# A change to a kernel

A Trainium2 kernel in raw Bass. Each change is traced through the code before it is run; then its result is given, and at the end why.

## The inputs

From the reference program:

~~~python
D_MODEL = 1024
BATCH = 1
SEQ = 1024
DEPTH = 2
DEC_BATCH = 1
DEC_SEQ = 64
PAST_LEN = 1024
CHUNK = 64
D_MIX = D_MODEL
A_WIDTH = D_MIX // 2
A_BLOCKS = 8
A_BLOCK_W = A_WIDTH // A_BLOCKS
CONV_W = 4
LRU_C = 8.0
B_HEAD_DIM = 64
B_WIDTH = D_MIX // 4
B_HEADS = B_WIDTH // B_HEAD_DIM
IDX_HEADS = 8
IDX_DIM = 32
TOPK_MAX = 256
C_HALF = 32
C_HEAD_DIM = 2 * C_HALF
C_WIDTH = D_MIX // 4
C_HEADS = C_WIDTH // C_HEAD_DIM
Q_BLOCK = 128
EPS = 1e-6
IN_SIZES = (A_WIDTH, A_WIDTH, B_WIDTH, B_WIDTH, B_WIDTH, B_WIDTH, IDX_HEADS * IDX_DIM, IDX_DIM, IDX_HEADS,
            C_WIDTH, C_WIDTH, C_WIDTH, C_WIDTH)
D_IN = sum(IN_SIZES)
kernel_name = 'hybrid_rglru_dsa_diffattn_stream_step'
~~~

The reference program's inputs, by name, type and shape:

~~~text
x_prompt: float32 [1, 1024, 1024]
x_sample: float32 [1, 64, 1024]
cache_a_conv: float32 [2, 1, 3, 512]
state_a_h: float32 [2, 1, 512]
cache_b_k: float32 [2, 1, 1024, 4, 64]
cache_b_v: float32 [2, 1, 1024, 4, 64]
cache_b_kidx: float32 [2, 1, 1024, 32]
cache_c_k: float32 [2, 1, 1024, 4, 64]
cache_c_v: float32 [2, 1, 1024, 4, 64]
norm_pre: float32 [2, 1024]
norm_post: float32 [2, 1024]
w_in: float32 [2, 1024, 3368]
w_out: float32 [2, 1024, 1024]
a_conv_w: float32 [2, 4, 512]
a_conv_b: float32 [2, 512]
a_rg_w: float32 [2, 8, 64, 64]
a_rg_b: float32 [2, 512]
a_in_w: float32 [2, 8, 64, 64]
a_in_b: float32 [2, 512]
a_lambda: float32 [2, 512]
c_lam_q1: float32 [2, 32]
c_lam_k1: float32 [2, 32]
c_lam_q2: float32 [2, 32]
c_lam_k2: float32 [2, 32]
c_subln: float32 [2, 64]
~~~

## The kernel

This version passes the check below. Parts that the changes do not touch are left out, as marked.

~~~python
import concourse.bass as bass
from concourse import mybir
from contextlib import ExitStack
DEPTH = 2
P = 128
DM = 1024
KT = DM // P
NPR, NSA = 1024, 64
N = NPR + NSA
NT = 9
SAMPLE = NT - 1
PAST = 1024
AW = 512
AJ = AW // P
TAPS = 4
AXW = (TAPS - 1) + NPR + (TAPS - 1) + NSA
ACW = AXW - (TAPS - 1)
AS0 = NPR + TAPS - 1
HB, DB = 4, 64
HC, DC = 4, 64
CHALF = 32
HI, DI = 8, 32
TOPK = 256
EPS = 1e-6
LRU_C = 8.0
BW = 256
UW = 256
BANK = 512
LOWEST = -3.4028234663852886e38
MASKED = -1e30
UNITS = ["iq", "ik", "ax0", "ax1", "cq", "bq", "ag0", "ag1", "ck", "bk", "cv", "bg", "cg", "bv"]
RING = 2
C_CONVW, C_CONVB, C_RB, C_IB, C_LAM, C_BUF, C_H0 = 0, 16, 20, 24, 28, 32, 44
C_GPRE, C_INIT, C_LAMV, C_SUB = 48, 56, 58, 58 + 4 * CHALF
C_N = C_SUB + DC
def rows(t):
    return P if t < SAMPLE else NSA
def width(t):
    return P * (t + 1) if t < SAMPLE else PAST + NSA
def pieces(w):
    return [(c, min(BANK, w - c)) for c in range(0, w, BANK)]
def even_pieces(w):
    n = -(-w // BANK)
    return [(w // n * i, BANK * i, w // n) for i in range(n)]
TOKENS = [(0, 384), (384, 384), (768, 320)]
FBANKS = 4
GATE = [(0, 364), (364, 364), (728, 363)]
TMG = {u: [(0, 2), (2, 4), (4, 6), (6, 8), (8, 9)] for u in UNITS[10:13]}
TMG[UNITS[13]] = [(0, 2), (2, 4), (4, 5), (5, 6), (6, 7), (7, 8), (8, 9)]
GATES_AT = [3, 6, 9, 12]
ROOT_AT = 16
SCORED = [t for t in range(NT) if width(t) > TOPK]
# ... lines 53 to 56 left out
SCW = _at
IXW = SCW // 2 + N
ORDER = [7, SAMPLE, 6, 0, 1, 2, 3, 4, 5]
BITS = 31
SPLITS = [6, 2, BITS - 8]
SHARED = 10
ACT_TILES = [6, 7, SAMPLE]
DVE_TILES = [t for t in SCORED if t not in ACT_TILES]
ND = len(DVE_TILES)
NS = len(SCORED)
COUNTS_AT = [0, 0, 1, 2, 2, 3, 4, 4, 5, 6]
FIRST_PROJ = 0
QUOTA = {0: (2, 3), 1: (2, 2), 2: (2, 2), 3: (3, 2), 4: (2, 2), 5: (2, 2), 6: (2, 1)}
YTR = 2
NARROW_MIX = (1, 3)
LATE, NEXT_LATE = ORDER[-1], ORDER[-2]
EARLY_X = [[0, 1, 2], [t for t in range(3, NT) if t not in ORDER[-2:]]]
NARROW_END = 7
FIRST_X = 3
EARLY_LOWS = 4
ROWS_AT = {-1: [("tm", "bv", 2), ("tm", "bv", 3)], 0: [("tm", "bv", 4)], 1: [("tm", "bv", 5), ("tm", "bv", 6)]}
LAST_ROWS = sum(ROWS_AT.values(), [])
def units_of(t, kind):
    return 2 if t == SAMPLE else 4
ATT = [(t, kind, h) for t in ORDER for kind in "CB" for h in range(units_of(t, kind))]
NTH = [ORDER.index(t) for t, _, _ in ATT]
FIRST = [NTH.index(n) for n in range(NT)] + [len(ATT)]
FIRST_B = [FIRST[n] + units_of(ORDER[n], "C") for n in range(NT)]
def maps_of(i):
    t, kind, _ = ATT[i]
    return 2 if kind == "C" else 1
def paired(i):
    return i == 0 or (i < len(ATT) and maps_of(i) == maps_of(i - 1) == 2)
def last_map(n, kind):
    i = (FIRST_B[n] if kind == "C" else FIRST[n + 1]) - 1
    return ("qk", i, maps_of(i) - 1)
def proj_steps(t):
    return KT if t == SAMPLE else 2 * KT
def mix_place(n):
    return 1 if n in NARROW_MIX else 2 if n == NT - 1 else 0
def same_place(n):
    return [m for m in range(n) if mix_place(m) == mix_place(n)]
# ... lines 99 to 106 left out
    def scores(i):
        if not begun[0] <= i < len(units):
            return []
        begun[0] = i + 1
        return [[("qk", i, m)] + ([("qk2", i, m)] if units[i][0] == SAMPLE else []) + [("exp", i, m)]
                for m in range(maps_of(i))]
# ... lines 113 to 188 left out
    def mm(u, s, p):
        return [("mm", u, s, p, k) for k in range(KT)]
    def between(products, at):
        new = []
        for k, product in enumerate(products):
            new += [("xt", at[k])] if k in at else []
            new.append(product)
        return new
# ... lines 197 to 202 left out
    def after_piece(done):
        new = []
        for late, parts in enumerate(((0,), (1,), (2,))):
            if done - late in GATES_AT:
                j = GATES_AT.index(done - late)
                new += [("ga", j, g, p) for p in parts for g in range(2)]
        if done == ROOT_AT:
            new.append(("root",))
        return new
# ... lines 212 to 241 left out
KPIECES = [(u, s, p) for u in ("ck", "bk") for s in range(2) for p in range(len(TOKENS))]
STAGE = 384
def moved(n):
    return sum(4 if u == "ck" else 2 for k, (u, _, _) in enumerate(KPIECES[:n]) if k % 2 == n % 2)
def put(n):
    return sum(4 if u == "ck" else 1 for k, (u, _, _) in enumerate(KPIECES[:n]) if k % 2 == n % 2)
STEPS = schedule()
FRONT = front()
STACKED = [n for n in range(NT) if ORDER[n] != SAMPLE]
PAD_C_AT = [FIRST_B[n] if ORDER[n] != SAMPLE else FIRST[n] + 1 for n in range(NT - 1)] + [None]
MAPS = [s for s in STEPS if s[0] == "qk"]
SLOT = {k: n for n, k in enumerate(MAPS)}
RINGJOB = {k: n for n, k in enumerate([("fm",) + s[1:4] if s[0] == "mm" else s for s in FRONT + LAST_ROWS
                                       if s[0] in ("ga", "tm") or (s[0] == "mm" and s[4] == 0)])}
RINGBANK = {k: 2 + k[2] % 2 if k[:2] == ("tm", "bv") else (n + 2) % FBANKS for k, n in RINGJOB.items()}
RINGNTH = {k: sum(RINGBANK[j] == RINGBANK[k] for j in list(RINGJOB)[:n]) for k, n in RINGJOB.items()}
RINGLAST = [max((k for k in RINGJOB if RINGBANK[k] == b), key=RINGJOB.get) for b in range(FBANKS)]
XJOB = {k: n for n, k in enumerate([s for s in FRONT if s[0] in ("xt", "iw", "iqs", "ix", "ixr")])}
UNIT_END = {u: ("fm", u, 1, 2) for u in UNITS[:10]} | {u: ("tm", u, len(TMG[u]) - 1) for u in UNITS[10:]}
UNIT_END["ik"] = ("fm", "ik", 0, 1)
IKW = N // 4
TJOB = {k: n for n, k in enumerate([s for s in STEPS if s[0] in ("tr", "ytr")])}
def halves_of(i):
    return 0 if maps_of(i) == 1 else 2 if width(ATT[i][0]) > BANK else 1
COMBINED = [0 if maps_of(i) == 1 else sum(halves_of(k) for k in range(i)) + 1 for i in range(len(ATT))]
def groups_of(i):
    return -(-(-(-width(ATT[i][0]) // P)) // 4)
def build(nc, x0, w_in, acst, gate_w, npost, w_out, ckT, kidxT, vcache,
          y, o_k, o_ik, o_v, o_conv, o_h):
    f32, bf16, i32, u16 = mybir.dt.float32, mybir.dt.bfloat16, mybir.dt.int32, mybir.dt.uint16
    ALU = mybir.AluOpType
    ACT = mybir.ActivationFunctionType
    X = mybir.AxisListType.X
    ctx = ExitStack()
    with ctx:
        f32r = mybir.dt.float32r
        room = [nc.sbuf_base]
        def region(name, cols):
            at = (room[0] + 31) // 32 * 32
            room[0] = at + 4 * cols
            return nc.alloc_sbuf_tensor_at(name, [P, cols], f32, offset=at), at
        def rounded(name, cols, at):
            return nc.alloc_sbuf_tensor_at(name, [P, cols], f32r, offset=at)
        def sb(name, cols, dt=f32):
            at = (room[0] + 31) // 32 * 32
            room[0] = at + cols * (2 if dt == bf16 else 4)
            return nc.alloc_sbuf_tensor_at(name, [P, cols], dt, offset=at)
# ... lines 289 to 342 left out
        qb = [rounded("qb_" + b, 4 * P, at)[:, :].rearrange("p (g c n) -> p g c n", g=2, c=2)
              for b, at in (("hi", at_xn + 4 * KT * DM), ("lo", at_w + 4 * 3904))]
        kraw_st = [r_q1[:, b * STAGE:(b + 1) * STAGE] for b in range(2)]
        klo_st = [rounded("klo%d" % b, STAGE, at_q0 + 4 * b * STAGE) for b in range(2)]
        gpost = r_ix[:, SCW // 2:SCW // 2 + DM]
        xres = r_sc[:, 4 * N:4 * N + DM]
        qsc = r_res[:, 0:4 * NSA].rearrange("p (c g n) -> p c g n", c=2, g=2)
        qsb = r_res[:, 8 * NSA:12 * NSA].rearrange("p (c h n) -> p c h n", c=2, h=2)
# ... lines 351 to 361 left out
        ysq = r_w[:, 2 * NT * P:2 * NT * P + DC]
        mixsq = r_w[:, :].bitcast(bf16)[:, 2 * (2 * NT * P + 1024 + DC):2 * (2 * NT * P + 1024 + DC) + DM]
        mixsq2 = mixsq.rearrange("p (s b) -> p s b", s=2)
        wg = r_res[:, :].rearrange("p (j g n) -> p j g n", j=AJ, g=2)
        res = r_res
        res2, gpost2 = (a[:, :].rearrange("p (s b) -> p s b", s=2) for a in (r_res, gpost))
        ssx, rsx = sm[:, 0:NT], sm[:, 16:16 + NT]
        iw = sm[:, 32:32 + NT * HI].rearrange("p (t h) -> p t h", t=NT)
# ... lines 370 to 378 left out
        msc, rsc = sm[:, 168:172], sm[:, 172:176]
        sso, rso, sso2 = sm[:, 176:178], sm[:, 178:180], sm[:, 180:181]
        hl = sm[:, 184:192].rearrange("p (j g) -> p j g", j=AJ)
        cvl = sm[:, 192:216].rearrange("p (j g c) -> p j g c", j=AJ, g=2)
# ... lines 383 to 389 left out
        ps = ctx.enter_context(nc.psum_tensor("ps", [P, 8 * BANK], f32))
        slot_ap = [ps[:, 0:3 * BANK], ps[:, 3 * BANK:6 * BANK]]
        tbank = ps[:, 6 * BANK:7 * BANK]
        obank = ps[:, 7 * BANK:7 * BANK + 2 * DC]
        banks = ps[:, :].rearrange("p (s b) -> p s b", b=BANK)
        mixbs = [banks[:, 2:4, :], banks[:, 4:6, :], banks[:, 0:2, :]]
        SEMS = []
        def sem(name):
            s = ctx.enter_context(nc.semaphore(name))
            SEMS.append(s)
            return s
# ... lines 401 to 407 left out
        o_filled, o_drained = sem("o_filled"), sem("o_drained")
        mix_filled, mix_drained = sem("mix_filled"), sem("mix_drained")
        x_in = [sem("x_in%d" % t) for t in range(NT)]
        cst_in, wg_zero, wg_in = sem("cst_in"), sem("wg_zero"), sem("wg_in")
# ... lines 412 to 418 left out
        dve_step, pool_step = sem("dve_step"), sem("pool_step")
# ... lines 420 to 423 left out
        qc_in, qb_in = sem("qc_in"), sem("qb_in")
        qs_ready, qp_zero = sem("qs_ready"), sem("qp_zero")
        kraw_ready, klo_ready, ksn_ready = sem("kraw_ready"), sem("klo_ready"), sem("ksn_ready")
        k_stored = [sem("k_stored0"), sem("k_stored1")]
        klo_in = [sem("klo_in0"), sem("klo_in1")]
        decay_done, gx_done = sem("decay_done"), sem("gx_done")
        m2_ready, root_ready = sem("m2_ready"), sem("root_ready")
        u_ready, h_ready, ya_ready = sem("u_ready"), sem("h_ready"), sem("ya_ready")
        hl_ready = sem("hl_ready")
        sel_ready = sem("sel_ready")
        cand_ready, act_counted = sem("cand_ready"), sem("act_counted")
        lam_s, lam_e, lam_ready = sem("lam_s"), sem("lam_e"), sem("lam_ready")
        negm_ready, comb_ready = sem("negm_ready"), sem("comb_ready")
        yh_ready, y_ready = sem("yh_ready"), sem("y_ready")
        yT_ready = sem("yT_ready")
        sso_ready, rso_ready, res_ready = sem("sso_ready"), sem("rso_ready"), sem("res_ready")
        xres_in, half_out = sem("xres_in"), sem("half_out")
        cst_next, w_next = sem("cst_next"), sem("w_next")
        end_filled, end_scaled, end_ready = sem("end_filled"), sem("end_scaled"), sem("end_ready")
        carry_sso, carry_rso, carry_mix = sem("carry_sso"), sem("carry_rso"), sem("carry_mix")
        carry_res, carry_stored = sem("carry_res"), sem("carry_stored")
        kc_in, gpost_in = sem("kc_in"), sem("gpost_in")
        wo_in, wo_in2 = sem("wo_in"), sem("wo_in2")
        stored, y_stored, ik_stored = sem("stored"), sem("y_stored"), sem("ik_stored")
        setup = ctx.enter_context(nc.semaphore("setup"))
        bits_made = ctx.enter_context(nc.semaphore("bits_made"))
        diag_made = ctx.enter_context(nc.semaphore("diag_made"))
        with nc.Block() as block:
            @block.sync
            def _(sp):
                for t in range(FIRST_X):
                    sp.dma_start(xt[t][:, :], x0[P * t:P * (t + 1), :]).then_inc(x_in[t], 16)
                    if t == 1:
                        sp.dma_start(cst[:, :], acst[0]).then_inc(cst_in, 16)
                sp.dma_start(ring[0], w_in[0, 0]).then_inc(w_ready[0], 16)
            @block.scalar
            def _(act):
                act.wait_ge(setup, 3)
                nc.scalar.activation(sm[64:P, 200:201], chunk[64:P, 0:1], ACT.Square)
# ... lines 463 to 486 left out
            def _(pool):
# ... lines 488 to 499 left out
                for h in range(2):
                    nc.gpsimd.tensor_copy(diag2[0:NSA, NSA * h:NSA * (h + 1)], diagm[0:NSA, 0:NSA])
        def on_slot(key, w=3 * BANK, r=P):
            slot = slot_ap[SLOT[key] % 2][0:r, :]
            if ATT[key[1]][0] != SAMPLE and SLOT[key] % 2:
                slot = slot[:, BANK:] if width(ATT[key[1]][0]) > BANK else ps[0:r, BANK:2 * BANK]
            return slot[:, 0:min(w, slot.shape[1])]
        def wait_filled(eng, key):
            n = SLOT[key]
            eng.wait_ge(filled[n % 2], n // 2 + 1)
        def wait_drained(eng, key):
            n = SLOT[key]
            eng.wait_ge(drained[n % 2], n // 2 + 1)
        def drains(ins, key):
            return ins.then_inc(drained[SLOT[key] % 2], 1)
        def on_ring(key, w=BANK, r=P):
            b = RINGBANK[key]
            return ps[0:r, BANK * b:BANK * b + w]
        def wait_ring_filled(eng, key):
            eng.wait_ge(ring_filled[RINGBANK[key]], RINGNTH[key] + 1)
        def wait_ring_drained(eng, key):
            eng.wait_ge(ring_drained[RINGBANK[key]], RINGNTH[key] + 1)
        def drains_ring(ins, key):
            return ins.then_inc(ring_drained[RINGBANK[key]], 1)
        def wait_unit(eng, u, s):
            for p in range(len(TOKENS)):
                wait_ring_drained(eng, ("fm", u, s, p))
        def on_x(key, w=2 * BANK, r=P):
            b = FBANKS + 2 * (XJOB[key] % 2)
            return ps[0:r, BANK * b:BANK * b + w]
        def wait_x_filled(eng, key):
            n = XJOB[key]
            eng.wait_ge(x_filled[n % 2], n // 2 + 1)
        def wait_x_drained(eng, key):
            n = XJOB[key]
            eng.wait_ge(x_drained[n % 2], n // 2 + 1)
        def drains_x(ins, key):
            return ins.then_inc(x_drained[XJOB[key] % 2], 1)
        def tokens_ready(eng):
            for key in RINGLAST:
                wait_ring_drained(eng, key)
        def sample_v(kt, kind, h):
            n = 2 * DB
            col = (0 if kind == "B" else BW) + n * h
            if kt < PAST // P:
                return vc[:, kt, col:col + n], P
            col = {"B": 0, "C": 2}[kind] * BW + n * h
            return vg[0:NSA, SAMPLE, col:col + n], NSA
# ... lines 548 to 578 left out
        def divide(dve, i, link):
# ... lines 580 to 597 left out
            if kind == "C":
                both = 4 // units_of(t, kind)
                for g in range(both):
# ... lines 601 to 604 left out
                    vec.scalar_tensor_tensor(ysq[0:r, :], yg, 1.0 / DC, yg, ALU.mult, ALU.mult,
                                             accum_out=msc[0:r, hg:hg + 1]).then_inc(yh_ready, 1)
        for layer in range(DEPTH):
            x_from = y if layer else x0
# ... lines 609 to 612 left out
            with nc.Block() as block:
                @block.sync
                def _(sp):
                    def load_next(t):
                        r0 = P * t
                        sp.dma_start(xt[t][0:rows(t), :], y[r0:r0 + rows(t), :]).then_inc(x_in[t], 16)
                    def load_unit(u):
                        if u >= RING:
                            wait_ring_filled(sp, UNIT_END[UNITS[u - RING]])
                        if UNITS[u] in ("cq", "ck"):
                            to, at = (a.rearrange("p k (s q d) -> p (k s) q d", s=2, q=4)
                                      for a in (ring[u % RING], w_in[layer, u]))
                            for q in range(4):
                                sp.dma_start(to[:, :, q, :], at[:, :, 2 * (q % 2) + q // 2, :])\
                                  .then_inc(w_ready[u % RING], 16)
                            return
                        sp.dma_start(ring[u % RING], w_in[layer, u]).then_inc(w_ready[u % RING], 16)
                    if has_prev:
                        load_unit(1)
                        r0 = P * LATE
                        sp.wait_ge(carry_res, 1)
                        sp.dma_start(y[r0:r0 + P, :], res[:, :]).then_inc(carry_stored, 16)
                    else:
                        for t in range(FIRST_X, NT):
# ... lines 637 to 677 left out
                    def cross_c(n):
                        r = rows(ORDER[n])
                        sp.wait_ge(qc_lo, 2 * STACKED.index(n) + 2)
                        for half in qc:
                            for q in range(4):
                                g, p0 = q % 2, CHALF * q
                                p1 = CHALF * (q + 1 - 2 * g)
                                sp.dma_start(half[p1:p1 + CHALF, g, :, 0:r].bitcast(f32),
                                             half[p0:p0 + CHALF, g, :, 0:r].bitcast(f32)).then_inc(qc_in, 16)
                    def cross_b(n):
                        r = rows(ORDER[n])
                        for half, ready in zip(qb, (qb_hi, qb_lo)):
                            sp.wait_ge(ready, 2 * STACKED.index(n) + 2)
                            for g in range(2):
                                sp.dma_start(half[DB * (1 - g):DB * (2 - g), g, :, 0:r].bitcast(f32),
                                             half[DB * g:DB * (g + 1), g, :, 0:r].bitcast(f32)).then_inc(qb_in, 16)
# ... lines 694 to 717 left out
                    def finish(n):
                        t = ORDER[n]
                        r, r0 = rows(t), P * t
                        if n >= 1:
                            sp.wait_ge(res_ready, n)
                        sp.dma_start(xres[0:r, :], x_from[r0:r0 + r, :]).then_inc(xres_in, 16)
                    def store(n):
                        t = ORDER[n]
                        r, r0 = rows(t), P * t
                        sp.wait_ge(res_ready, n + 1)
                        sp.dma_start(y[r0:r0 + r, :], res[0:r, :]).then_inc(y_stored, 16)
                    if has_prev:
                        sp.wait_ge(carry_stored, 16)
# ... lines 731 to 733 left out
                    for s in STEPS:
# ... lines 735 to 746 left out
                        elif s[0] == "rows" and s not in deferred:
                            if s == ended:
                                r0 = P * LATE
                                sp.wait_ge(res_ready, NT)
                                sp.dma_start(y[r0:r0 + P, 0:BANK], res[:, 0:BANK]).then_inc(y_stored, 16)
                                sp.wait_ge(end_ready, 1)
                                sp.dma_start(y[r0:r0 + P, BANK:DM], res[:, BANK:DM]).then_inc(y_stored, 16)
                                continue
                            store(s[1])
# ... lines 756 to 766 left out
                    if has_next:
                        sp.wait_ge(w_next, 16)
                        sp.wait_ge(cst_next, 16)
                        sp.wait_ge(xres_in, 16 * NT)
                    sp.wait_ge(y_stored, 16 * (NT - len(deferred) // 2 + (0 if has_next else 1)))
                    sp.wait_ge(stored, 16 * 6)
                    sp.wait_ge(ik_stored, 16)
                @block.gpsimd
                def _(pool):
                    steps = [0]
                    def link(ins):
                        steps[0] += 1
                        ins.then_inc(pool_step, 1)
                        pool.wait_ge(pool_step, steps[0])
                    def root_x(t, n):
                        r = rows(t)
                        pool.wait_ge(ss_ready, n)
                        link(nc.gpsimd.tensor_scalar(rsx[0:r, t:t + 1], ssx[0:r, t:t + 1], 1.0 / DM, EPS,
                                                     ALU.mult, ALU.add))
                        nc.gpsimd.tensor_tensor(rsx[0:r, t:t + 1], rsx[0:r, t:t + 1], mhalf[0:r, 0:1],
                                                ALU.pow).then_inc(rs_ready, 1)
                    if has_prev:
# ... lines 789 to 793 left out
                        pool.wait_ge(carry_mix, 1)
                        nc.gpsimd.tensor_tensor(res[:, :], res[:, :], xres[:, :], ALU.add).then_inc(carry_res, 1)
                        root_x(LATE, 1)
                        pool.wait_ge(carry_stored, 16)
# ... lines 798 to 910 left out
                    for s in STEPS:
# ... lines 912 to 940 left out
                            if has_next and s[1] == len(ATT) - 1:
                                for k, tt in enumerate(EARLY_X[0]):
                                    root_x(tt, base + k + 1)
                        elif s[0] == "square":
                            n = s[1]
                            r = rows(ORDER[n])
                            b = n % 2
                            pool.wait_ge(sso_ready, n + 1)
                            if ORDER[n] == SAMPLE or (n == NT - 1 and not has_next):
                                link(nc.gpsimd.tensor_tensor(sso[0:r, b:b + 1], sso[0:r, b:b + 1], sso2[0:r, :], ALU.add))
                            link(nc.gpsimd.tensor_scalar(rso[0:r, b:b + 1], sso[0:r, b:b + 1], 1.0 / DM, EPS,
                                                         ALU.mult, ALU.add))
                            nc.gpsimd.tensor_tensor(rso[0:r, b:b + 1], rso[0:r, b:b + 1], mhalf[0:r, 0:1],
                                                    ALU.pow).then_inc(rso_ready, 1)
                        elif s[0] == "rows":
                            n = s[1]
                            r = rows(ORDER[n])
                            if s == ended:
                                pool.wait_ge(end_scaled, 1)
                                pool.wait_ge(xres_in, 16 * NT)
                                nc.gpsimd.tensor_tensor(res[:, 0:BANK], res[:, 0:BANK], xres[:, 0:BANK], ALU.add)\
                                  .then_inc(res_ready, 1)
                                continue
                            pool.wait_ge(mix_drained, n + 1)
                            pool.wait_ge(xres_in, 16 * (n + 1))
                            nc.gpsimd.tensor_tensor(res[0:r, :], res[0:r, :], xres[0:r, :], ALU.add)\
                              .then_inc(res_ready, 1)
                            if has_next and n == NT - 2:
                                for k, tt in enumerate(EARLY_X[1] + [NEXT_LATE]):
                                    root_x(tt, base + len(EARLY_X[0]) + k + 1)
                @block.scalar
                def _(act):
                    def square_x(t, n, src):
                        r = rows(t)
                        if n > 1:
                            act.wait_ge(ss_ready, n - 1)
                        nc.scalar.activation(xsq[0:r, :], src[0:r, :], ACT.Square,
                                             accum_out=ssx[0:r, t:t + 1]).then_inc(ss_ready, 1)
                    if has_prev:
                        b = (NT - 1) % 2
                        nc.scalar.activation(xsq.rearrange("p (s b) -> p s b", s=2), mixbs[mix_place(NT - 1)], ACT.Square,
                                             accum_out=sso[:, b:b + 1]).then_inc(carry_sso, 1)
                    else:
                        for t in range(NT):
# ... lines 985 to 989 left out
                    act.wait_ge(sp_e, 1)
                    nc.scalar.activation(spt[:, 1, :], spt[:, 0, :], ACT.Exp, scale=-1.0).then_inc(sp_e, 1)
                    if has_prev:
                        act.wait_ge(carry_res, 1)
                        act.wait_ge(carry_sso, 1)
                        square_x(LATE, 1, res)
                    def evac_fm(u, s, p):
                        key = ("fm", u, s, p)
# ... lines 998 to 1044 left out
                        else:
                            scale = {"cq": CHALF ** -0.5, "bq": DB ** -0.5}.get(u, 1.0)
                            ins = nc.scalar.activation(qk[:, QK0[u] + s, c0:c0 + cn], src, ACT.Copy, scale=scale)
                        drains_ring(ins, key)
                    def weights_out():
                        key = ("iw",)
                        wait_x_filled(act, key)
                        nc.scalar.activation(sm[:, 32:32 + SAMPLE * HI], on_x(key, SAMPLE * HI), ACT.Copy)
                        drains_x(nc.scalar.activation(sm[0:NSA, 32 + SAMPLE * HI:32 + NT * HI],
                                                      on_x(key, NT * HI)[0:NSA, SAMPLE * HI:NT * HI], ACT.Copy), key)
                    def stack_out(t, half):
                        key = ("iqs", t, half)
                        r = rows(t)
                        wait_x_filled(act, key)
                        if t in SCORED[2:] and half == 0:
                            wait_x_filled(act, ("ix", SCORED[SCORED.index(t) - 2], HI - 1))
                        src = on_x(key).rearrange("p (g n) -> p g n", g=2)[:, :, 0:2 * r]\
                            .rearrange("p g (c n) -> p g c n", c=2)
                        drains_x(nc.scalar.activation(iqs4[SCORED.index(t) % 2][:, 2 * half:2 * half + 2, :, 0:r], src,
                                                      ACT.Copy), key)
                    def relu_out(key, n):
                        wait_x_filled(act, key)
                        if n >= 2:
                            act.wait_ge(rl_used, n - 1)
                        scale = (DI ** -0.5) * (HI ** -0.5)
                        if key == ("ixr",):
                            drains_x(nc.scalar.activation(rl[n % 2][0:NSA, 0:HI * NSA], on_x(key, HI * NSA, NSA),
                                                          ACT.Relu, scale=scale), key)
                            return
                        t = key[1]
                        r, w = rows(t), min(width(t), PAST)
                        pcs = even_pieces(w)
                        cn = pcs[0][2]
                        src = on_x(key, 2 * BANK, r).rearrange("p (b n) -> p b n", b=2)[:, 0:len(pcs), 0:cn]
                        dst = rl[n % 2][0:r, 0:w].rearrange("p (b n) -> p b n", b=len(pcs))
                        drains_x(nc.scalar.activation(dst, src, ACT.Relu, scale=scale), key)
                    def gate_out(j, g, p):
# ... lines 1082 to 1102 left out
                        act.wait_ge(cvl_done, j + 1)
                        nc.scalar.activation(ax[j][:, 0:ACW], tw[b], ACT.Exp, scale=nsp8[:, j:j + 1]).then_inc(ez_ready, 1)
                        act.wait_ge(ez_ready, j + 1)
                        nc.scalar.activation(tw[b], tw[b], ACT.Tanh, scale=sp4[:, j:j + 1]).then_inc(tanh_ready, 1)
                    def rows_out(u, g):
                        key = ("tm", u, g)
# ... lines 1109 to 1124 left out
                    def count_out(b):
                        act.wait_ge(cand_ready, b + 1)
                        for t in ACT_TILES:
                            c, r = SCORED.index(t), rows(t)
                            nc.scalar.activation(unsel[t][0:r, :], sc[t][0:r, :], ACT.Sign, scale=-1.0,
                                                 bias=cb.bitcast(f32)[0:r, c:c + 1],
                                                 accum_out=cnt[0:r, c:c + 1]).then_inc(act_counted, 1)
                    n = 0
                    for s in FRONT:
                        if s[0] == "mm" and s[4] == KT - 1:
                            evac_fm(s[1], s[2], s[3])
                        elif s[0] == "root":
                            act.wait_ge(m2_ready, AJ)
                            nc.scalar.activation(tall, tall, ACT.Sqrt, scale=-1.0).then_inc(root_ready, 1)
                        elif s[0] == "iw":
                            weights_out()
# ... lines 1141 to 1153 left out
                    for s in STEPS:
                        if s in deferred:
                            continue
                        if s[0] == "exp":
# ... lines 1158 to 1164 left out
                            ins = nc.scalar.activation(ex[2 * (i % 2) + m][0:r, 0:w], on_slot(("qk", i, m), w, r), ACT.Exp,
                                                       bias=negm[0:r, c:c + 1], accum_out=den[0:r, c:c + 1])
                            drains(ins, ("qk", i, m))
                            nmap += 1
# ... lines 1169 to 1182 left out
                        elif s == ("rows", NT - 2):
                            if has_next:
                                for k, tt in enumerate(EARLY_X[1]):
                                    act.wait_ge(x_in[tt], 16 if has_prev else 32)
                                    square_x(tt, base + len(EARLY_X[0]) + k + 1, xt[tt])
                                act.wait_ge(res_ready, NT - 1)
                                square_x(NEXT_LATE, base + NT - 1, res)
                        elif s == ("div", len(ATT) - 1) and has_next:
                            for k, tt in enumerate(EARLY_X[0]):
                                act.wait_ge(x_in[tt], 16 if has_prev else 32)
                                square_x(tt, base + k + 1, xt[tt])
                        elif s[0] == "square":
                            n = s[1]
                            r = rows(ORDER[n])
                            halves = n == NT - 1 and not has_next
                            if not halves:
                                act.wait_ge(mix_filled, n + 1)
                            mixb = mixbs[mix_place(n)]
                            if n >= 1:
                                act.wait_ge(sso_ready, n)
                            if n >= 2:
                                act.wait_ge(rso_ready, n - 1)
                            if halves:
                                act.wait_ge(end_filled, 1)
                                nc.scalar.activation(mixsq2[:, 0, :], mixb[:, 0, :], ACT.Square,
                                                     accum_out=sso2[:, :])
                                act.wait_ge(mix_filled, n + 1)
                                nc.scalar.activation(mixsq2[:, 1, :], mixb[:, 1, :], ACT.Square,
                                                     accum_out=sso[:, n % 2:n % 2 + 1]).then_inc(sso_ready, 1)
                                continue
                            if ORDER[n] == SAMPLE:
                                act.wait_ge(y_stored, 16 * n)
                                nc.scalar.activation(res2[0:r, 1, :], mixb[NSA:P, 1, :], ACT.Copy).then_inc(half_out, 1)
                                nc.scalar.activation(mixsq2[0:r, 0, :], mixb[0:r, 0, :], ACT.Square,
                                                     accum_out=sso[0:r, n % 2:n % 2 + 1])
                                act.wait_ge(half_out, 1)
                                nc.scalar.activation(mixsq2[0:r, 1, :], res2[0:r, 1, :], ACT.Square,
                                                     accum_out=sso2[0:r, :]).then_inc(sso_ready, 1)
                                continue
                            nc.scalar.activation(mixsq2[0:r, :, :], mixb[0:r, :, :], ACT.Square,
                                                 accum_out=sso[0:r, n % 2:n % 2 + 1]).then_inc(sso_ready, 1)
                @block.vector
                def _(dve):
                    steps = [0]
                    def link(ins):
                        steps[0] += 1
                        ins.then_inc(dve_step, 1)
                        dve.wait_ge(dve_step, steps[0])
# ... lines 1231 to 1241 left out
                    def scale_x(t, n, src):
                        r = rows(t)
                        dve.wait_ge(rs_ready, n)
                        vec.tensor_scalar(xt[t][0:r, :], src[0:r, :], rsx[0:r, t:t + 1], None,
                                          ALU.mult).then_inc(xs_ready, 1)
                    if not has_prev:
                        scale_x(0, 1, xt[0])
                    for t in range(NT):
                        if not has_prev and t + 1 < 3:
                            scale_x(t + 1, t + 2, xt[t + 1])
                        if has_prev and t == 3:
                            b = (NT - 1) % 2
                            dve.wait_ge(carry_rso, 1)
                            vec.scalar_tensor_tensor(res2[:, :, :], mixbs[mix_place(NT - 1)], rso[:, b:b + 1],
                                                     gpost2[:, :, :], ALU.mult, ALU.mult).then_inc(carry_mix, 1)
                        if has_prev and t == LATE:
                            scale_x(LATE, 1, res)
                        r = rows(t)
                        key = ("xt", t)
                        wait_x_filled(dve, key)
                        src = on_x(key, DM).rearrange("p (k n) -> p k n", k=KT)[:, :, 0:r]
                        g = cst[:, C_GPRE:C_GPRE + KT].unsqueeze(2).to_broadcast([P, KT, r])
                        drains_x(vec.tensor_tensor(xnT[:, :, P * t:P * t + r], src, g, ALU.mult), key)
# ... lines 1265 to 1355 left out
                    def count(bound, tiles, op=ALU.is_ge):
                        for t in tiles:
                            c = SCORED.index(t)
                            b = bound if isinstance(bound, float) else bound[0:rows(t), c:c + 1]
                            ins = vec.tensor_scalar(unsel[t][0:rows(t), :], sc[t][0:rows(t), :], b, None,
                                                    op, ALU.add, accum_out=cnt[0:rows(t), c:c + 1])
                        return ins
# ... lines 1363 to 1375 left out
                    def search(first, rounds):
                        for b in range(first, first + rounds):
                            link(count(cb.bitcast(f32), SCORED))
                            link(vec.tensor_scalar(kb, cnt, float(TOPK), float(2 ** (BITS - 1 - b)),
                                                   ALU.is_lt, ALU.mult))
                            if b + 1 < BITS:
                                link(vec.scalar_tensor_tensor(cb, kb, bits[:, b + 1:b + 2], cb,
                                                              ALU.bitwise_or, ALU.bitwise_xor))
                            else:
                                link(vec.tensor_tensor(cb, cb, kb, ALU.bitwise_xor))
# ... lines 1386 to 1450 left out
                    for c, t in enumerate(SCORED):
                        r, w = rows(t), width(t)
                        ins = vec.tensor_scalar(unsel[t][0:r, :], sc[t][0:r, :], thr[0:r, c:c + 1], None,
                                                ALU.is_gt, ALU.add, accum_out=cnt[0:r, c:c + 1])
                    link(ins)
                    link(vec.tensor_scalar(need, cnt, -1.0, float(TOPK), ALU.mult, ALU.add))
# ... lines 1457 to 1470 left out
                    for s in STEPS:
# ... lines 1472 to 1478 left out
                                wait_drained(dve, MAPS[nmap - 4])
                            vec.tensor_reduce(negm[0:r, c:c + 1], on_slot(s, w, r), X, ALU.max, negate=True)\
                               .then_inc(negm_ready, 1)
                            nmap += 1
                        elif s[0] == "tr":
                            if ATT[s[1]][1] == "B":
                                evac_pT(dve, vec.tensor_copy, s[1], s[2])
                        elif s[0] == "comb":
                            combine(dve, link, s[1], first[s[1]])
                        elif s[0] == "div":
                            divide(dve, s[1], link)
                            if has_next and s[1] == len(ATT) - 1:
                                for k, tt in enumerate(EARLY_X[0]):
                                    scale_x(tt, base + k + 1, xt[tt])
                        elif s[0] == "rows" and s not in deferred:
                            n = s[1]
                            r = rows(ORDER[n])
                            mixb = mixbs[mix_place(n)]
                            dve.wait_ge(rso_ready, n + 1)
                            if n == 0:
                                dve.wait_ge(gpost_in, 16)
                            else:
                                dve.wait_ge(y_stored, 16 * n)
                            if s == ended:
                                scale = rso[:, n % 2:n % 2 + 1]
                                vec.scalar_tensor_tensor(res2[:, 0, :], mixb[:, 0, :], scale, gpost2[:, 0, :],
                                                         ALU.mult, ALU.mult).then_inc(end_scaled, 1)
                                link(vec.scalar_tensor_tensor(res2[:, 1, :], mixb[:, 1, :], scale, gpost2[:, 1, :],
                                                              ALU.mult, ALU.mult))
                                dve.wait_ge(xres_in, 16 * NT)
                                vec.tensor_tensor(res[:, BANK:DM], res[:, BANK:DM], xres[:, BANK:DM], ALU.add)\
                                   .then_inc(end_ready, 1)
                                continue
                            if ORDER[n] == SAMPLE:
                                for j, src in enumerate((mixb[0:r, 0, :], res2[0:r, 1, :])):
                                    ins = vec.scalar_tensor_tensor(res2[0:r, j, :], src, rso[0:r, n % 2:n % 2 + 1],
                                                                   gpost2[0:r, j, :], ALU.mult, ALU.mult)
                                ins.then_inc(mix_drained, 1)
                                continue
                            vec.scalar_tensor_tensor(res2[0:r, :, :], mixb[0:r, :, :],
                                                            rso[0:r, n % 2:n % 2 + 1], gpost2[0:r, :, :],
                                                     ALU.mult, ALU.mult).then_inc(mix_drained, 1)
                            if has_next and n == NT - 2:
                                for k, tt in enumerate(EARLY_X[1]):
                                    scale_x(tt, base + len(EARLY_X[0]) + k + 1, xt[tt])
                                scale_x(NEXT_LATE, base + NT - 1, res)
                @block.tensor
                def _(pe):
                    def wait_free(key):
                        n = SLOT[key]
                        if n >= 2:
                            pe.wait_ge(drained[n % 2], n // 2)
                    def fills(ins, key):
                        ins.then_inc(filled[SLOT[key] % 2], 1)
                    def wait_ring_free(key):
                        if RINGNTH[key]:
                            pe.wait_ge(ring_drained[RINGBANK[key]], RINGNTH[key])
                        elif has_prev and RINGBANK[key] < 2:
                            pe.wait_ge(carry_mix, 1)
                    def fills_ring(ins, key):
                        ins.then_inc(ring_filled[RINGBANK[key]], 1)
                    def wait_x_free(key):
                        n = XJOB[key]
                        if n >= 2:
                            pe.wait_ge(x_drained[n % 2], n // 2)
                    def fills_x(ins, key):
                        ins.then_inc(x_filled[XJOB[key] % 2], 1)
                    def transpose_x(t):
                        r = rows(t)
                        key = ("xt", t)
                        wait_x_free(key)
                        if not has_prev:
                            pe.wait_ge(xs_ready, t + 1)
                        elif t == LATE:
                            pe.wait_ge(xs_ready, 1)
                        for k in range(KT):
                            ins = nc.tensor.transpose(on_x(key)[:, P * k:P * k + r], xt[t][0:r, P * k:P * (k + 1)],
                                                      ident[0:r, 0:r])
                        fills_x(ins, key)
                    def unit_in(u):
                        n = UNITS.index(u)
                        loaded = [1 + 3 * (v in ("cq", "ck")) for v in UNITS[n % RING:n + 1:RING]]
                        if has_prev and n % RING == 0:
                            loaded = loaded[1:]
                        if loaded:
                            pe.wait_ge(w_ready[n % RING], 16 * sum(loaded))
                        return ring[n % RING]
# ... lines 1566 to 1592 left out
                    def head_weights():
                        key = ("iw",)
                        for p in range(2):
                            wait_ring_drained(pe, ("fm", "ik", 0, p))
                        wait_x_free(key)
                        for t in range(NT):
                            ins = nc.tensor.transpose(on_x(key)[0:rows(t), HI * t:HI * (t + 1)],
                                                      iwT[:, P * t:P * t + rows(t)], ident[0:HI, 0:HI])
                        fills_x(ins, key)
                    def stack(t, half):
                        key = ("iqs", t, half)
                        r = rows(t)
                        wait_x_free(key)
                        for g in (2 * half, 2 * half + 1):
                            rg = slice(DI * g, DI * (g + 1))
                            b0 = BANK * (g % 2)
                            for n, m in enumerate((selh, sell)):
                                ins = nc.tensor.matmul(on_x(key)[:, b0:b0 + 2 * r], m[rg, :],
                                                       iq3[n][rg, :, P * t:P * t + r], start=(n == 0), stop=(n == 1))
                        fills_x(ins, key)
                    def index(t, h):
                        key = ("ix", t, h)
                        if h == 0:
                            wait_x_drained(pe, ("iqs", t, 0))
                            wait_x_drained(pe, ("iqs", t, 1))
                        wait_x_free(key)
                        q = iqs4[SCORED.index(t) % 2][:, h % 4, h // 4, :]
                        keys = iks if t < SAMPLE else ikcs
                        for c0, b0, cn in even_pieces(min(width(t), PAST)):
                            ins = nc.tensor.matmul(on_x(key)[:, b0:b0 + cn], q, keys[:, c0:c0 + cn], start=True, stop=True)
                        fills_x(ins, key)
                    def index_rest():
                        key = ("ixr",)
                        wait_x_free(key)
                        for h in range(HI):
                            q = iqs4[SCORED.index(SAMPLE) % 2][:, h % 4, h // 4, :]
                            ins = nc.tensor.matmul(on_x(key)[:, NSA * h:NSA * (h + 1)], q, iks[:, NPR:N],
                                                   start=True, stop=True)
                        fills_x(ins, key)
# ... lines 1632 to 1699 left out
                    for s in STEPS:
# ... lines 1701 to 1813 left out
                        elif s[0] == "proj":
# ... lines 1815 to 1845 left out
                            if part == proj_steps(t) - 1:
                                ins.then_inc(mix_filled, 1)
                            elif n == NT - 1 and part == KT - 1 and not has_next:
                                ins.then_inc(end_filled, 1)
            nums = sorted(s.num for s in SEMS)
            nc.sync.sem_clear(range(nums[0], nums[-1] + 1))
            nc.all_engine_barrier()
def kernel(x_prompt, x_sample, cache_a_conv, state_a_h, cache_b_k, cache_b_v, cache_b_kidx, cache_c_k, cache_c_v,
# ... lines 1854 to 1859 left out
    L = DEPTH
# ... lines 1861 to 1868 left out
    def cols(name):
        a, n = col[name]
        return w[..., a:a + n]
# ... lines 1872 to 1879 left out
    def channels(a, n):
        return np.asarray(a).reshape(L, n, AJ, P).transpose(0, 3, 1, 2)
# ... lines 1882 to 1893 left out
    def heads_first(a):
        return np.asarray(a).reshape(L, PAST, 2, P).transpose(0, 3, 2, 1)
# ... lines 1896 to 1911 left out
    args = [nc.dram_tensor(n, a.shape, mybir.dt.float32, kind="ExternalInput").ap() for n, a in arrays.items()]
    args += [nc.dram_tensor(n, s, mybir.dt.float32, kind="ExternalOutput").ap() for n, s in outs.items()]
# ... lines 1914 to 1922 left out
    def group(g):
        s = slice(0, NPR) if g == 0 else slice(NPR, N)
        return [c(o_conv[g]), c(o_h[g]), c(o_k[0][:, None, s]), c(o_v[0][:, None, s]), c(o_ik[:, None, s]),
                c(o_k[1][:, None, s]), c(o_v[1][:, None, s])]
    return tuple([c(y[None, 0:NPR]), c(y[None, NPR:N])] + group(0) + group(1))
~~~

## The check

Each version is built for the chip and then run in the instruction-level simulator with its race detector on. The run must end, and the outputs must be finite and agree with the reference within bounds. A version can fail by a data race, a semaphore race, a deadlock, NaN or inf, wrong values, a read of memory that it has not written, or a refusal by the build. The simulator fills memory that was never written with NaN and refuses most reads of bytes that still belong to an earlier tile. The race detector takes semaphore waits and drains, with what follows from them, as order. Queue order serves between TensorE's matmuls and transposes, except in the row-tile case below; on another engine it does not order a compute instruction's write after an earlier compute instruction's read, whatever the distance. It also counts as data races, when nothing orders them, two engines on one PSUM bank and 32-partition quadrant, reads included; two matmuls from different row tiles of one tiling mode into one bank and quadrant; and two Pool instructions in which different Q7 cores both read or both write the same 16 partitions, the cores being counted from each operand's start partition. A wait on an engine's compute instruction covers its earlier compute instructions. Most reads of SBUF or PSUM bytes last written under another tensor's name are refused, padding included.

## Change 1, to the kernel above

~~~diff
--- before.py
+++ after.py
@@ -439,7 +439,7 @@
         sso_ready, rso_ready, res_ready = sem("sso_ready"), sem("rso_ready"), sem("res_ready")
         xres_in, half_out = sem("xres_in"), sem("half_out")
         cst_next, w_next = sem("cst_next"), sem("w_next")
-        end_filled, end_scaled, end_ready = sem("end_filled"), sem("end_scaled"), sem("end_ready")
+        end_filled, end_ready = sem("end_filled"), sem("end_ready")
         carry_sso, carry_rso, carry_mix = sem("carry_sso"), sem("carry_rso"), sem("carry_mix")
         carry_res, carry_stored = sem("carry_res"), sem("carry_stored")
         kc_in, gpost_in = sem("kc_in"), sem("gpost_in")
@@ -956,10 +956,6 @@
                             n = s[1]
                             r = rows(ORDER[n])
                             if s == ended:
-                                pool.wait_ge(end_scaled, 1)
-                                pool.wait_ge(xres_in, 16 * NT)
-                                nc.gpsimd.tensor_tensor(res[:, 0:BANK], res[:, 0:BANK], xres[:, 0:BANK], ALU.add)\
-                                  .then_inc(res_ready, 1)
                                 continue
                             pool.wait_ge(mix_drained, n + 1)
                             pool.wait_ge(xres_in, 16 * (n + 1))
@@ -1494,20 +1490,24 @@
                             n = s[1]
                             r = rows(ORDER[n])
                             mixb = mixbs[mix_place(n)]
-                            dve.wait_ge(rso_ready, n + 1)
+                            if s != ended:
+                                dve.wait_ge(rso_ready, n + 1)
                             if n == 0:
                                 dve.wait_ge(gpost_in, 16)
                             else:
                                 dve.wait_ge(y_stored, 16 * n)
                             if s == ended:
                                 scale = rso[:, n % 2:n % 2 + 1]
-                                vec.scalar_tensor_tensor(res2[:, 0, :], mixb[:, 0, :], scale, gpost2[:, 0, :],
-                                                         ALU.mult, ALU.mult).then_inc(end_scaled, 1)
-                                link(vec.scalar_tensor_tensor(res2[:, 1, :], mixb[:, 1, :], scale, gpost2[:, 1, :],
-                                                              ALU.mult, ALU.mult))
+                                dve.wait_ge(end_filled, 1)
+                                link(vec.tensor_tensor(res2[:, 0, :], mixb[:, 0, :], gpost2[:, 0, :], ALU.mult))
+                                dve.wait_ge(mix_filled, n + 1)
+                                link(vec.tensor_tensor(res2[:, 1, :], mixb[:, 1, :], gpost2[:, 1, :], ALU.mult))
                                 dve.wait_ge(xres_in, 16 * NT)
-                                vec.tensor_tensor(res[:, BANK:DM], res[:, BANK:DM], xres[:, BANK:DM], ALU.add)\
-                                   .then_inc(end_ready, 1)
+                                dve.wait_ge(rso_ready, n + 1)
+                                vec.scalar_tensor_tensor(res[:, 0:BANK], res[:, 0:BANK], scale, xres[:, 0:BANK],
+                                                         ALU.mult, ALU.add).then_inc(res_ready, 1)
+                                vec.scalar_tensor_tensor(res[:, BANK:DM], res[:, BANK:DM], scale, xres[:, BANK:DM],
+                                                         ALU.mult, ALU.add).then_inc(end_ready, 1)
                                 continue
                             if ORDER[n] == SAMPLE:
                                 for j, src in enumerate((mixb[0:r, 0, :], res2[0:r, 1, :])):
~~~

### Trace

1. The diff, hunk by hunk.
- Hunk 1 drops the semaphore `end_scaled` from `SEMS`; `end_filled` and `end_ready` stay.
- Hunk 2 removes Pool's work in `if s == ended:`. It had two waits (`end_scaled` 1, `xres_in` 16 * NT), one add on `res[:, 0:BANK]`, and one `res_ready` increment.
- Hunk 3 moves the final tile's tail onto the Vector engine. `rso_ready` is waited for late, and `end_filled` 1 and `mix_filled` n + 1 are new waits. Two `tensor_tensor` multiplies read `mixb` banks and `gpost2` and write `res2`. Two `scalar_tensor_tensor` then read `res`, `rso` and `xres` and write `res`, giving `res_ready` and `end_ready`.

2. Where does the tail run? The definition of `ended` is left out. The branch uses `xres_in` 16 * NT and `LATE`'s rows, and the ACT counterpart is `halves = n == NT - 1 and not has_next`. So it is n = 8 in layer 1. `mix_place(8)`: 8 is not in `NARROW_MIX` (1, 3), and n == NT - 1, so it is 2. `mixbs[2]` is `banks[:, 0:2, :]`, hence `mixb[:, 0, :]` is PSUM bank 0 and `mixb[:, 1, :]` is bank 1. `ORDER[8]` is 5, so all 128 partitions are in use.

3. Does the removed semaphore leave a dangling user? The printed uses are Pool's wait and the Vector increment, both deleted. `sem_clear` ranges over the numbers of the remaining semaphores. Nothing printed names `end_scaled` any more, so this closes.

4. Does `res_ready` still reach 9, and in order? Pool gives 8 for n = 0..7, and the new Vector instruction gives the ninth. Pool's eighth must come before the ninth. Vector first waits `dve.wait_ge(y_stored, 16 * n)`, that is 128. Eight stores are needed, and `store(7)` waits `res_ready` 8. The ninth therefore follows the eighth, so SP's `sp.wait_ge(res_ready, NT)` can only be met by the Vector instruction. No semaphore race arises here.

5. Could the tail hang? PE gives `end_filled` at `part == KT - 1` and the ninth `mix_filled` at the last part. Neither waits on Vector's tail in a printed line, though the lines of `proj` before them are left out. `xres_in` 144 comes from `finish(8)`, which waits `res_ready` 8, already given. `rso_ready` 9 comes from Pool's square step after `sso_ready` 9, which ACT gives after its two squares. ACT waits `sso_ready` 8, `rso_ready` 7, `end_filled` and `mix_filled`; none depends on Vector's tail. SP's final `y_stored` wait is 16 * (9 - 0 + 1) = 160, or 8 whole-tile stores plus two halves. No cycle is seen.

6. Are the SBUF accesses of the tail ordered? `res` of n = 7 is stored before `y_stored` 128, so overwriting `res` is safe. `link` makes both products complete before the next instruction, so the in-place reads of `res` see them. `xres` is guarded by `xres_in` 144 and `rso` by `rso_ready` 9. The last two instructions touch disjoint column ranges. SP stores the first half after `res_ready` 9 and the second after `end_ready` 1. This closes.

7. Are the operands legal? Each `tensor_tensor` takes one PSUM input and one SBUF input (`gpost2`). The Trainium skill's PSUM page allows at most one PSUM tensor input per VectorE instruction, and that holds. The later pair reads only SBUF, with both tensor inputs starting at partition 0. The output goes to SBUF. The shapes are all [128, 512]. Legal.

8. Are the values the same? Before: (mix * rso) * gpost + xres. After: (mix * gpost) * rso + xres, equal up to fp32 rounding. Each half gets one product and one add. There is no numeric fault.

9. Does PE's write overlap Vector's early read? After `end_filled` 1, PE is filling the second half while Vector reads bank 0. The split by halves on ACT's side reads `mixb[:, 0, :]` at the same point, and `end_filled` marks the end of the first KT steps. The exact matmul destinations are left out. If the first KT parts fill bank 0 and the rest bank 1, the banks differ and PE does not meet Vector.

10. Does ACT's read of bank 0 overlap Vector's read of bank 0? ACT:
`act.wait_ge(end_filled, 1)` then `nc.scalar.activation(mixsq2[:, 0, :], mixb[:, 0, :], ACT.Square, ...)`.
Vector: `dve.wait_ge(end_filled, 1)` then `vec.tensor_tensor(res2[:, 0, :], mixb[:, 0, :], ...)`.
Both read bank 0, partitions 0 to 127, after the same increment. Before the change Vector waited `rso_ready` 9, which followed `sso_ready` 9, which followed both ACT squares. That chain is now waited for only before the two last instructions.

11. Is there another chain for bank 0? Vector's remaining earlier wait is `y_stored` 128. It leads to `res_ready` 8, then `mix_drained` and `xres_in` for n = 7, then `rso_ready` 8, then ACT's square of n = 7. It stops short of ACT's square of n = 8. In the other direction, ACT waits `sso_ready` 8, `rso_ready` 7 and `end_filled` 1; no semaphore from the Vector tail appears. Neither read is ordered before the other.

12. Bank 1 repeats it. ACT waits `mix_filled` 9 and squares `mixb[:, 1, :]`; Vector waits `mix_filled` 9 and multiplies `mixb[:, 1, :]`. Vector's `link` orders only its own products. ACT's second square is equally unordered with Vector's second product.

13. Do two reads count? The Trainium skill's PSUM page states that ScalarE read with VectorE read on one bank and 32-partition quadrant raises a collision, with wrong data for the colliding readers. The check also counts reads against reads. All four quadrants are shared here.

14. Weighing. Legality, values, counts and SBUF order close. The fault is the ACT/Vector pair on bank 0, then again on bank 1, in layer 1's last tile. Missing order is certain from the printed waits; actual overlap in time is likely too, since PE's `end_filled` can release both engines together. Nothing found fails earlier. The forecast is a data race by PSUM bank conflict.

Verdict before the run: it fails with a data race (chance of passing: 4 in 100).

### Result

The version failed with a data race.

~~~text
PsumBankConflict: PSUM bank conflict (core 0): DVE READ(ps) and the earlier Activation READ(ps) both use PSUM bank 0, partitions 0-31, and nothing orders them: the earlier instruction is Activation instruction #943 and engine DVE is only synchronized with Activation instructions through #942.
Prior Instruction I-9436 : ACT Activation wait:S[end_filled]>=1 out=[dt.bfloat16@r_w_56_set+6784:[[8832, 128], [1, 512]], dt.float32@sm_68_set+180:[[256, 128], [1, 1]]] in=[dt.float32@ps_set:[[4096, 128], [1, 512]], 0, 1, 0] func=ActivationFunctionType.Square 
Current Instruction I-11479 : DVE TensorTensor wait:S[end_filled]>=1 out=[dt.float32@r_res_57_set:[[1024, 128], [1, 512]]] in=[dt.float32@ps_set:[[4096, 128], [1, 512]], dt.float32@r_ix_54_set+2656:[[3744, 128], [1, 512]]] op=AluOpType.mult  update:S[dve_step]++1
~~~

## Trying a fix

Steps 10 to 12 already found this fault. Activation #943, I-9436, is ACT's first square; DVE's I-11479 is the first product. Both wait only for `end_filled` 1. A repair must put each product behind ACT's square of its own bank, still ahead of `rso_ready` 9.

~~~diff
--- before.py
+++ after.py
@@ -440,5 +440,5 @@
         xres_in, half_out = sem("xres_in"), sem("half_out")
         cst_next, w_next = sem("cst_next"), sem("w_next")
-        end_filled, end_ready = sem("end_filled"), sem("end_ready")
+        end_filled, end_squared, end_ready = sem("end_filled"), sem("end_squared"), sem("end_ready")
         carry_sso, carry_rso, carry_mix = sem("carry_sso"), sem("carry_rso"), sem("carry_mix")
         carry_res, carry_stored = sem("carry_res"), sem("carry_stored")
@@ -1202,5 +1202,5 @@
                                 act.wait_ge(end_filled, 1)
                                 nc.scalar.activation(mixsq2[:, 0, :], mixb[:, 0, :], ACT.Square,
-                                                     accum_out=sso2[:, :])
+                                                     accum_out=sso2[:, :]).then_inc(end_squared, 1)
                                 act.wait_ge(mix_filled, n + 1)
                                 nc.scalar.activation(mixsq2[:, 1, :], mixb[:, 1, :], ACT.Square,
@@ -1499,7 +1499,7 @@
                             if s == ended:
                                 scale = rso[:, n % 2:n % 2 + 1]
-                                dve.wait_ge(end_filled, 1)
+                                dve.wait_ge(end_squared, 1)
                                 link(vec.tensor_tensor(res2[:, 0, :], mixb[:, 0, :], gpost2[:, 0, :], ALU.mult))
-                                dve.wait_ge(mix_filled, n + 1)
+                                dve.wait_ge(sso_ready, n + 1)
                                 link(vec.tensor_tensor(res2[:, 1, :], mixb[:, 1, :], gpost2[:, 1, :], ALU.mult))
                                 dve.wait_ge(xres_in, 16 * NT)
~~~

`end_squared` 1 follows ACT's bank 0 square and `sso_ready` 9 follows its bank 1 square; through ACT's own waits they also cover PE's fills. The first product can still meet ACT only on different banks. The new semaphore takes the place of the dropped `end_scaled`, and neither ACT wait depends on the Vector tail, so no cycle is seen. What remains is a second fault resting on left-out `proj` or `ended` lines, which seems unlikely. Chance of passing: 91 in 100.

The patched version passed the check.

The run confirms that ordering each product after ScalarE's square of its bank cures the race; it was not run on a chip. The patch gives up the overlap of square and product on one bank. "Both wait only for `end_filled` 1" is too strong: ScalarE also waits `sso_ready` 8 and `rso_ready` 7, Vector `y_stored` 128; none orders the pair. “A repair must put each product behind ACT's square of its own bank” is too strict as well: a square placed behind the product of its bank would also order the pair. The bank 1 wait was not tested alone.

## Why change 1 failed

Two engines' accesses to one PSUM bank and 32-partition quadrant need an order between them, reads included; the check counts this. Before the change, `dve.wait_ge(rso_ready, n + 1)` stood ahead of both products and supplied it; the change moved that wait below them. The Trainium skill's PSUM page gives the effect on a chip: ScalarE and VectorE reads that overlap there raise `PSUM_COLLISION`, and the colliding readers mostly get wrong data.

The trace in hindsight. The forecast was right, and steps 10 and 13 decided it. Step 11 rightly ended the chain from `y_stored` 128 at the square of n = 7. It overstated in calling that Vector's remaining earlier wait: `end_filled` leads back through PE, and Vector has waits in earlier steps; its conclusion holds. Step 8 counts one product for each half where its own formula has two multiplications; its conclusion holds. Steps 2, 5 and 9 rested on left-out lines: `ended`, `deferred`, the lines of `proj` and the matmul destinations. The message shows that the branch was reached and that its first half is bank 0. The bank 1 pair of step 12 is in the printed code but was not reported; the patched version orders it with the `sso_ready` wait.

To carry over. When a wait on a late result is moved below a PSUM access, check whether it was also the only order against another engine's access to the same bank and quadrant; two reads with no order between them count too.
